# A change to a kernel

A Trainium2 kernel in raw Bass. Each change is traced through the code before it is run; then its result is given, and at the end why.

## The inputs

From the reference program:

~~~python
D_MODEL = 1024
BATCH = 1
SEQ = 256
DEPTH = 2
CHUNK = 64
Q_BLOCK = 128
D_MIX = D_MODEL
N_GROUPS = 4
GROUP_WIDTH = D_MIX // N_GROUPS
HEAD_DIM = 64
GROUP_HEADS = GROUP_WIDTH // HEAD_DIM
MLA_Q_LORA = D_MODEL // 4
MLA_KV_LORA = D_MODEL // 8
MLA_NOPE = HEAD_DIM
MLA_ROPE = HEAD_DIM // 2
MLA_V = HEAD_DIM
ROPE_BASE = 10000.0
DIFF_QK = HEAD_DIM // 2
IDX_HEADS = 8
IDX_DIM = 32
TOPK_MAX = 256
CONV_WIDTH = 3
NUM_BUCKETS = 32
MAX_DISTANCE = 128
N_BIAS_HEADS = 2 * GROUP_HEADS + GROUP_HEADS
NORM_EPS = 1e-6
NEG = -1e30
IN_COLS = sum(w for _, w in IN_SPLITS)
GRID_W = 64
CTX_LEN = 256
WIN_H = 8
WIN_W = 16
HD_A = 64
H_A = D_MODEL // 2 // HD_A
H_B = 4
DV_B = D_MODEL // 2 // H_B
DK_B = DV_B // 2
MLSTM_CHUNK = 64
HD_C = 128
H_C = D_MODEL // HD_C
KV_C = max(H_C // 4, 1)
ROPE_THETA = 10000.0
N_EXPERTS = 16
EXP_PER_GROUP = N_EXPERTS // N_GROUPS
TOP_K = 2
D_FF_EXPERT = D_MODEL // 2
N_EVEN = (DEPTH + 1) // 2
N_ODD = DEPTH // 2
D_MIX_2 = H_A * HD_A + H_B * DV_B
def setup_inputs(seed=0):
    out = dict(first_inputs(seed))
    for name, value in second_inputs(seed + 1).items():
        if name != "x":
            out[name + "_2"] = value
    return out
def setup_inputs(seed=0):
    import zlib
    import numpy as np
    out = dict(_drawn_inputs(seed))
    spreads = {}
    factors = {'mla_qa_g': 4.393,
     'mla_kva_g': 2.927,
     'na_q_norm_g_2': 4.927,
     'na_k_norm_g_2': 8.0,
     'na_rpb_2': 64.0,
     'gqa_q_norm_g_2': 8.0,
     'gqa_k_norm_g_2': 7.853}
    for name, (base, spread) in spreads.items():
        noise = np.random.default_rng([zlib.crc32(name.encode()), seed]).standard_normal(out[name].shape)
        drawn = base * np.exp(spread * noise) if base else spread * noise
        out[name] = __import__('jax').numpy.asarray(drawn.astype(out[name].dtype))
    for name, factor in factors.items():
        out[name] = (out[name] * factor).astype(out[name].dtype)
    return out
~~~

## The kernel

This version passes the check below. Parts that the changes do not touch are left out, as marked.

~~~python
import math
from contextlib import ExitStack
import numpy as np
import concourse.bass as bass
from concourse import mybir
F32 = mybir.dt.float32
ALU = mybir.AluOpType
ACT = mybir.ActivationFunctionType
AX = mybir.AxisListType.X
P = 128
D = 1024
KC = D // P
# ... lines 13 to 27 left out
NBUCKET, MAXDIST = 32, 128
# ... lines 29 to 31 left out
NAH = 8
EXPERTS = 16
FF = 512
RING = 6
SLOT = 2048
COLS, _o = {}, 0
for _n, _w in (("a_cq", 256), ("a_ckv", 128), ("a_krope", 32), ("a_gate", 256), ("b_q", 256), ("b_k", 256),
               ("b_v", 256), ("b_gate", 256), ("c_q", 256), ("c_k", 256), ("c_v", 256), ("c_qidx", 256),
               ("c_kidx", 32), ("c_widx", 8), ("c_gate", 256), ("d_b", 256), ("d_c", 256), ("d_h", 256),
               ("d_gate", 256)):
    COLS[_n] = _o
    _o += _w
CONST, _o = {}, 0
# ... lines 45 to 51 stand in the diff
ROW, _o = {}, 0
for _n, _w in (("norm_g", 16), ("final_g", 8), ("mix_g", 16), ("ffn_g", 16), ("c", 8), ("c_ctx", 8), ("qa_g", 4),
               ("kva_g", 2), ("conv", 12), ("subln", 2), ("na_q", 1), ("na_k", 1), ("gqa_q", 1), ("gqa_k", 1),
               ("ml_g", 4)):
    ROW[_n] = _o
    _o += _w
ROWS_A = _o
ADA_ROWS = DEPTH * 6 * KC
INPUTS = ["x", "norm_g", "w_in", "mla_qa_g", "mla_w_uq", "mla_kva_g", "mla_w_ukv", "diff_lambda", "diff_subln_g",
          "conv_w", "w_out", "rel_bias", "final_g", "c_2", "ctx_2", "c_ctx_2", "ada_w_2", "ada_b_2",
          "norm_mix_g_2", "norm_ffn_g_2", "even_w_in_2", "even_w_out_2", "na_q_norm_g_2", "na_k_norm_g_2",
          "na_rpb_2", "mlstm_gate_b_2", "mlstm_norm_g_2", "odd_w_in_2", "odd_w_out_2", "gqa_q_norm_g_2",
          "gqa_k_norm_g_2", "router_w_2", "router_b_2", "exp_w1_2", "exp_w3_2", "exp_w2_2"]
SEEN = [[[0], [0, 1], [0, 1, 2], [0, 1, 2, 3]], [[0, 1], [1], [0, 1, 2, 3], [0, 1, 3]]]
RANGES = [[(0, 1, 4), (1, 2, 4), (2, 3, 4)], [(0, 2, 4), (1, 0, 1), (1, 2, 4), (3, 2, 3)]]
def constants():
    t = np.zeros((P, CONST_W), np.float32)
    def put(name, a):
        lo, hi = CONST[name]
        t[:a.shape[0], lo:hi] = a
    i = np.arange(P)
    put("ident", np.eye(P))
# ... lines 74 to 79 stand in the diff
        if k % 32 < 16:
            r1[k + 16, k] = -1
        else:
            r1[k - 16, k] = 1
    put("rot1", r1)
    r2 = np.zeros((P, P))
    for k in range(0, P, 2):
        r2[k + 1, k] = -1
        r2[k, k + 1] = 1
    put("rot2", r2)
    put("halves", (i[:, None] // 64 == i[None, :] // 64))
    put("ones", np.ones((P, P)))
    put("late", 1e30 * (i[:, None] > i[None, :]))
    put("early", 1e30 * (i[:, None] < i[None, :]))
    diag = np.where((i[:, None] < 64) & (i[None, :] >= 64), NEG, 0.0)
    put("chunk", np.concatenate([diag, np.zeros((P, P)), diag], 1))
    pos = np.arange(S, dtype=np.float32)
    inv = (np.float32(10000.0) ** (-np.arange(16, dtype=np.float32) / np.float32(16))).astype(np.float32)
    ang = (pos[None, :] * inv[i % 16][:, None]).astype(np.float32)
    put("cos1", np.cos(ang))
    put("sin1", np.sin(ang))
    inv = (np.float32(10000.0) ** (-np.arange(32, dtype=np.float32) / np.float32(32))).astype(np.float32)
    at = np.stack([(np.arange(S) // GRID), (np.arange(S) % GRID)]).astype(np.float32)
    f = i // 2
    ang = (at[f // 32] * inv[f % 32][:, None]).astype(np.float32)
    put("cos2", np.cos(ang))
    put("sin2", np.sin(ang))
    rel = np.arange(3 * P) - (2 * P - 1)
    nb = NBUCKET // 2
    me = nb // 2
    n = np.abs(rel)
    nf = np.maximum(n, me).astype(np.float32)
    large = me + (np.log(nf / np.float32(me)) / np.float32(math.log(MAXDIST / me)) * np.float32(nb - me)).astype(np.int32)
    bucket = np.where(rel > 0, nb, 0) + np.where(n < me, n, np.minimum(large, nb - 1))
    put("bucket", np.arange(NBUCKET)[:, None] == bucket[None, :])
    put("rank", np.tile(EXPERTS - np.arange(EXPERTS), (P, 1)))
    window = np.zeros((32, GRID, P), np.float32)
    qc = i % GRID
    start = np.clip(qc - WIN // 2, 0, GRID - WIN)
# ... lines 119 to 123 left out
def build(nc, dr, const_d, window_d, out_d, bias_d, ada_d, xrow_d, yrow_d):
    with ExitStack() as ctx:
        def sb(name, shape):
            return ctx.enter_context(nc.sbuf_tensor(name, shape, F32))
        def sem(name):
            return ctx.enter_context(nc.semaphore(name))
# ... lines 130 to 146 left out
        neg_lam = sb("neg_lam", [P, DEPTH])
        rel_tab = sb("rel_tab", [32, 12])
        rpb_in = sb("rpb_in", [120, 31])
        rpb_t = sb("rpb_t", [32, 120])
        gate_b = sb("gate_b", [P, 16])
        router_b = sb("router_b", [P, EXPERTS])
        router_w = sb("router_w", [P, KC, 32])
        root = sb("root", [P, 2, T2])
        sub_g = sb("sub_g", [P, DEPTH])
        rstd = sb("rstd", [P, T2])
        probs = sb("probs", [P, 2, 512])
        probs_t = sb("probs_t", [P, 2, 512])
# ... lines 159 to 165 stand in the diff
            def take(*shape):
                n = int(np.prod(shape))
                lo = at[0]
                at[0] += n
                assert at[0] <= ARENA, at[0]
                v = arena[:, lo:lo + n]
                if len(shape) == 2:
                    v = v.rearrange("p (a b) -> p a b", a=shape[0])
                if len(shape) == 3:
                    v = v.rearrange("p (a b c) -> p a b c", a=shape[0], b=shape[1])
                return v
            return take
        def tile_of(d, i):
            return d[bass.ds(i * P, P), :]
        def cst(name, rows=P):
            lo, hi = CONST[name]
            return const[0:rows, lo:hi]
        ident = cst("ident")
# ... lines 184 to 207 left out
        rel_row = arena[0:12, ARENA - 3 * P:ARENA]
# ... lines 209 to 219 left out
        window = arena[0:32, ARENA - GRID * P:ARENA].rearrange("p (c q) -> p c q", c=GRID)
# ... lines 221 to 244 left out
        yo_t = t4(8, S)
        t5 = phase()
        h_tok = t5(4, D)
        y_two = t5(4, D)
        x_rows = t5(D)
        xg_t = t5(KC, P)
        silu_t, act_s = t5(FF), t5(FF)
        act_t = t5(4, P)
        y_rows = t5(D)
        score, sel, pick, work = (t5(4, EXPERTS) for _ in range(4))
        spread = t5(4, EXPERTS)
        row_f = t5(2, 4)
        part = t5(2, 4)
# ... lines 258 to 263 stand in the diff
        top = t5(4)
        top2 = t5(4)
        out_tok = arena[:, 0:NB * D].rearrange("p (b d) -> p b d", b=NB)
        row_of = ctx.enter_context(nc.sbuf_tensor("row_of", [P, 2, 4], mybir.dt.uint32))
        most_i = ctx.enter_context(nc.sbuf_tensor("most_i", [P, DEPTH], mybir.dt.int32))
        zeros = h_t[:, 3 * D:4 * D]
        FAM = ("proj", "score", "turn", "outp")
        bank = {f: [ctx.enter_context(nc.psum_tensor(f"ps_{f}{i}", [P, 512], F32)) for i in range(2)] for f in FAM}
        filled = {f: sem(f"{f}_filled") for f in FAM}
        drained = {f: sem(f"{f}_drained") for f in FAM}
        ring_loaded = [sem(f"ring_loaded{i}") for i in range(RING)]
        setup_loaded = sem("setup_loaded")
        later_loaded = sem("later_loaded")
# ... lines 277 to 310 left out
        head_sq_ready = sem("head_sq_ready")
        head_ready = sem("head_ready")
        gate_abs_ready = sem("gate_abs_ready")
        gate_soft_ready = sem("gate_soft_ready")
        gate_ready = sem("gate_ready")
        scan_ready = sem("scan_ready")
        wgt_ready = sem("wgt_ready")
        wgt_masked = sem("wgt_masked")
        chosen_ready = sem("chosen_ready")
        row_ready = sem("row_ready")
        zeros_ready = sem("zeros_ready")
        zeroed = sem("zeroed")
        scattered = sem("scattered")
# ... lines 324 to 329 stand in the diff
            for n in ("zeros", "zeroed", "weights", "x", "pe", "act", "dve", "stored"))
        stream = []
        def k_cols(w, c0, n, k=KC):
            return w.rearrange("(k p) n -> p k n", p=P)[:, :, c0:c0 + n]
        def slot_view(buf, k, n, base=0):
            return ring[:, buf, base:base + k * n].rearrange("p (k n) -> p k n", k=k)
        def add(*parts):
            stream.append(parts)
        PROJ1 = [("a_cq", 256), ("a_ckv", 160), ("c_kidx", 40), ("c_qidx", 256), ("b_q", 256), ("b_k", 256),
                 ("b_v", 256), ("a_gate", 256), "uq", "ukv", ("b_gate", 256), ("c_q", 256), ("c_k", 256),
                 ("c_v", 256), ("c_gate", 256), ("d_b", 256), ("d_c", 256), ("d_h", 256), ("d_gate", 256)]
        for l in range(DEPTH):
# ... lines 342 to 382 left out
        TILES = [T2 // P, S // P]
# ... lines 384 to 386 left out
        SETUP = [(x_in[:, 1], dr["x"].rearrange("o (b p) d -> (o p) b d", p=P)),
# ... lines 388 to 407 left out
        SETUP_A = 16 * len(SETUP)
# ... lines 409 to 419 left out
        def _(pe):
            use = {f: 0 for f in FAM}
            slot = [0]
            def claim(f):
# ... lines 424 to 427 left out
                return bank[f][k % 2]
            def weights():
                n = slot[0]
                pe.wait_ge(ring_loaded[n % RING], landed[n])
                return n % RING
            def done_with(f):
                slot_end[slot[0]] = (filled[f], use[f])
                slot[0] += 1
            def got(f, k):
                pe.wait_ge(drained[f], k)
            def chain(out, pairs, ready=None):
                for i, (w, a) in enumerate(pairs):
                    if ready:
                        ready(i)
                    last = pe.matmul(out, w, a, start=(i == 0), stop=(i == len(pairs) - 1))
                return last
            def feature_major(h, n, t0=0, ready=None):
                buf = weights()
                w = slot_view(buf, KC, 256)
                if n == S:
                    b = claim("proj")
                    for c in range(2):
                        last = chain(b[:, c * S:(c + 1) * S],
                                     [(w[:, k, c * P:(c + 1) * P], h[:, k, t0:t0 + n]) for k in range(KC)],
                                     ready if c == 0 else None)
                    last.then_inc(filled["proj"], 1)
                else:
                    for c in range(2):
                        b = claim("proj")
                        chain(b[:, 0:n], [(w[:, k, c * P:(c + 1) * P], h[:, k, t0:t0 + n]) for k in range(KC)]
# ... lines 458 to 472 left out
            def norm(h, n):
# ... lines 474 to 477 left out
                def pairs(lo, hi):
                    for q in range(lo, hi):
                        pe.wait_ge(sq_ready, base + q + 1)
                        for k in (2 * q, 2 * q + 1):
                            last = pe.matmul(b[:, 0:n], cst("ones"), h[:, k, :], start=(k == 0), stop=(k == KC - 1))
# ... lines 483 to 498 left out
            pe.wait_ge(setup_loaded, SETUP_A)
# ... lines 500 to 510 left out
            def later_setup():
                pe.wait_ge(later_loaded, SETUP_B)
                b = claim("proj")
                pe.matmul(b[0:12, 0:3 * P], rel_tab[:, :], cst("bucket", 32), start=True, stop=True
# ... lines 515 to 524 left out
            def modulation():
                b = claim("proj")
                for half in range(2):
# ... lines 528 to 532 left out
                    if half == 0:
                        ada_n[0] += 1
                        last.then_inc(ada_used, 1)
                        slot_end[slot[0]] = (ada_used, ada_n[0])
                        slot[0] += 1
# ... lines 538 to 576 left out
            for l in range(DEPTH):
# ... lines 578 to 600 left out
                if l == 0:
                    pe.wait_ge(bias_loaded, 16)
                    for h in range(0, 12, 2):
                        b = claim("proj")
                        chain(b[:, :], [(cst("flip"), shifted[:, h * S:(h + 2) * S])]).then_inc(filled["proj"], 1)
# ... lines 606 to 608 left out
                pe.matmul(b[:, 0:S], cst("rot1"), ckv_kr[:, 1, :], start=True, stop=True).then_inc(filled["outp"], 1)
                pe.wait_ge(lora_sq_ready, l + 1)
                b = claim("proj")
                chain(b[:, 0:S], [(cst("ones"), lora_sq[:, k, :]) for k in range(2)])
                chain(b[:, S:2 * S], [(cst("ones"), lora_sq[:, 2, :])]).then_inc(filled["proj"], 1)
# ... lines 614 to 655 left out
                pe.matmul(b[:, 0:S], cst("rot1"), qr_raw, start=True, stop=True).then_inc(filled["outp"], 1)
# ... lines 657 to 677 left out
                for h in range(HEADS):
                    def scores(h=h):
                        p0, r0 = 64 * (h % 2), 32 * h
                        block_scores([qn_t[p0:p0 + 64, h // 2, :], qrot[r0:r0 + 32, :]],
                                     [kn_t[p0:p0 + 64, h // 2, :], krot[r0:r0 + 32, :]], [table(cst("chunk"))])
# ... lines 683 to 705 left out
                chain(b[:, :], [(cst("halves"), o_sq)]).then_inc(filled["proj"], 1)
# ... lines 707 to 731 left out
            def head_sums(sel, buf):
# ... lines 733 to 735 left out
                chain(b[:, :], [(cst(sel), buf[:, (head_n[0] - 1) % 2, :])]).then_inc(filled["proj"], 1)
# ... lines 737 to 823 left out
            def running_max(i):
# ... lines 825 to 827 left out
                tri = cst("early" if d else "late").unsqueeze(1).to_broadcast([P, 4, P])
# ... lines 829 to 874 left out
            def experts(l):
                n = T2 if l == 0 else S
                t0 = T2 - n
# ... lines 878 to 886 left out
                for t in range(n // P):
# ... lines 888 to 892 left out
                    if t == 0:
                        got("proj", k_logit)
                        b = claim("proj")
                        for u in range(n // P):
                            last = pe.matmul(b[:, u * EXPERTS:(u + 1) * EXPERTS], logit_t[:, u * P:(u + 1) * P],
                                             cst("quarters"), start=True, stop=True)
                        last.then_inc(filled["proj"], 1)
                        mark["router", l] = use["proj"]
                mark["h_tok", l] = use["proj"]
                pe.wait_ge(chosen_ready, l + 1)
                b = claim("score")
                ne = n // P * EXPERTS
                chosen = spread[:, 0:n // P, :].rearrange("p b e -> p (b e)")
                chain(b[:, 0:ne], [(cst("before"), chosen)])
                chain(b[:, ne:2 * ne], [(cst("ones"), chosen)]).then_inc(filled["score"], 1)
                m = moe[l] = {**use, "slot": slot[0]}
                p0, s0, t0, o0, n0 = m["proj"], m["score"], m["turn"], m["outp"], m["slot"]
                m["ends"] = [("proj", p0 + 1, 1)] * 2 + [("score", s0 + 1, 2)] * 2 + [("outp", o0 + 1, 2), ("outp", o0 + 2, 2)]
                for c, (f, v, per) in enumerate(m["ends"]):
                    slot_end[n0 + RING * (EXPERTS - 1) + c] = (filled[f], v + per * (EXPERTS - 1))
                def weights_of(e, c):
# ... lines 914 to 921 stand in the diff
                            last = pe.transpose(b[:, j * P:(j + 1) * P], x_rows[:, (4 * q + j) * P:(4 * q + j + 1) * P], ident)
                        last.then_inc(filled["turn"], 1)
                def hidden(e, f, c):
                    b = bank[f][m[f] % 2]
                    for q in range(2):
                        w = weights_of(e, c + q)
                        for k in range(4):
                            last = pe.matmul(b[:, :], xg_t[:, 4 * q + k, :], w[:, k, :],
                                             start=(q + k == 0), stop=(q + k == 4))
                    last.then_inc(filled[f], 1)
                def gate(e):
                    pe.wait_ge(drained["turn"], t0 + 2 + 2 * e)
                    pe.wait_ge(drained["proj"], p0 + e)
                    hidden(e, "proj", 0)
                def act_turned(e):
                    pe.wait_ge(drained["score"], s0 + 1 + 2 * e)
                    b = bank["score"][(s0 + 1) % 2]
                    for j in range(4):
                        last = pe.transpose(b[:, j * P:(j + 1) * P], act_s[:, j * P:(j + 1) * P], ident)
                    last.then_inc(filled["score"], 1)
                def output(e):
                    pe.wait_ge(drained["score"], s0 + 2 + 2 * e)
                    for q in range(2):
                        w = weights_of(e, 4 + q)
                        pe.wait_ge(drained["outp"], o0 + q - 1 + 2 * e)
                        chain(bank["outp"][(o0 + q) % 2][:, :], [(act_t[:, k, :], w[:, k, :]) for k in range(4)]
# ... lines 948 to 954 stand in the diff
                with pe.Fori(1, EXPERTS - 1) as e:
                    gate(e)
                    act_turned(e - 1)
                    hidden(e, "score", 2)
                    rows_turned(e + 1)
                    output(e - 1)
                e = EXPERTS - 1
                gate(e)
                act_turned(e - 1)
                hidden(e, "score", 2)
                output(e - 1)
                act_turned(e)
# ... lines 967 to 970 left out
                slot[0] += RING * EXPERTS
# ... lines 972 to 975 left out
                with pe.If(pe.value_load(most_i[0:1, l:l + 1], min_val=0, max_val=n) > P):
                    wv = [slot_view((n0 + c) % RING, 4, FF) for c in range(RING)]
                    def tile(i, first=False):
                        pe.wait_ge(of_weights[l], 96 + 96 * i)
                        pe.wait_ge(of_x[l], 16 + 16 * i)
                        for q in range(2):
                            for j in range(4):
                                last = pe.transpose(bank["turn"][q][:, j * P:(j + 1) * P],
                                                    x_rows[:, (4 * q + j) * P:(4 * q + j + 1) * P], ident)
                        last.then_inc(of_pe[l], 1)
                        pe.wait_ge(of_dve[l], 1 + 3 * i)
                        for f, c in (("proj", 0), ("score", 2)):
                            last = chain(bank[f][0][:, :], [(xg_t[:, k, :], wv[c + k // 4][:, k % 4, :]) for k in range(KC)])
                        last.then_inc(of_pe[l], 1)
                        pe.wait_ge(of_dve[l], 2 + 3 * i)
                        for j in range(4):
                            last = pe.transpose(bank["score"][1][:, j * P:(j + 1) * P], act_s[:, j * P:(j + 1) * P], ident)
                        last.then_inc(of_pe[l], 1)
                        pe.wait_ge(of_dve[l], 3 + 3 * i)
                        if not first:
                            pe.wait_ge(of_act[l], 2 * i)
                        for q in range(2):
                            last = chain(bank["outp"][q][:, :], [(act_t[:, k, :], wv[4 + q][:, k, :]) for k in range(4)])
                        last.then_inc(of_pe[l], 1)
                    tile(0, True)
                    with pe.Fori(1, more) as i:
                        tile(i)
                for t in range(n // P):
                    pe.wait_ge(mixed, 4 * l + t + 1)
                    for c in range(0, KC, 4):
                        b = claim("turn")
                        for j in range(4):
                            last = pe.transpose(b[:, j * P:(j + 1) * P], h_tok[:, t, (c + j) * P:(c + j + 1) * P], ident)
# ... lines 1009 to 1013 left out
            for c in range(6):
# ... lines 1015 to 1028 left out
                chain(b[:, :], [(cst("rot2"), raw[:, c % 2, :])]).then_inc(filled["outp"], 1)
# ... lines 1030 to 1063 left out
        def _(act):
            use = {f: 0 for f in FAM}
            steps = [0]
            def take(f):
# ... lines 1068 to 1070 left out
                return bank[f][k % 2]
            def step(ins):
                steps[0] += 1
                ins.then_inc(scalar_step, 1)
                act.wait_ge(scalar_step, steps[0])
# ... lines 1076 to 1081 left out
            def squares(h, t0, n, wait):
                for q in range(4):
                    act.wait_ge(*wait(q))
                    act.activation(h[:, 2 * q:2 * q + 2, :], x_t[:, 2 * q:2 * q + 2, t0:t0 + n], ACT.Square
                                   ).then_inc(sq_ready, 1)
            def rms_root(n):
                evac(root[:, 0, 0:n], ACT.Sqrt, n, scale=1.0 / D, bias=EPS)
            for dst, src in SETUP:
                act.dma_start(dst, src).then_inc(setup_loaded, 16)
# ... lines 1091 to 1121 left out
            for l in range(DEPTH):
# ... lines 1123 to 1134 left out
                act.activation(widx.rearrange("p a b -> p (a b)"), b[:, S:S + 16], ACT.Copy, scale=IDX_SCALE
# ... lines 1136 to 1141 left out
                act.activation(root[:, 0, 0:S], b[:, 0:S], ACT.Sqrt, scale=1.0 / 256, bias=EPS)
                act.activation(root[:, 0, S:2 * S], b[:, S:2 * S], ACT.Sqrt, scale=1.0 / 128, bias=EPS
                               ).then_inc(drained["proj"], 1)
                evac(bq_t, scale=DIFF_SCALE)
# ... lines 1146 to 1156 left out
                evac(qn_t, scale=MLA_SCALE)
                evac(qr_raw, n=S, scale=MLA_SCALE)
# ... lines 1159 to 1161 left out
                evac(sq_t, scale=DSA_SCALE)
# ... lines 1163 to 1178 left out
                evac(root[:, 0, :], ACT.Sqrt, scale=1.0 / 64, bias=EPS)
# ... lines 1180 to 1190 left out
            def shift(h, l, which, n):
                for c in range(KC):
                    xn[0] += 1
                    act.wait_ge(xn_ready, xn[0])
                    for i, s in enumerate((1, 0) if n == T2 else (0,)):
                        v = h[:, c, i * S:(i + 1) * S]
                        ins = act.activation(v, v, ACT.Identity, scale=gain[:, l, which, s, c:c + 1],
# ... lines 1198 to 1203 left out
            def head_root(i, width, scale=True):
                if i >= 2:
                    act.wait_ge(head_ready, i - 1)
                evac(root[:, i % 2, :], ACT.Sqrt, scale=1.0 / width if scale else 1.0, bias=EPS if scale else EPS * width)
# ... lines 1208 to 1225 left out
            step(act.activation(g_soft, g_abs, ACT.Exp, scale=-1.0))
# ... lines 1227 to 1234 left out
            for c in range(2):
                evac(mq_t[:, c, :], scale=64 ** -0.5)
# ... lines 1237 to 1250 left out
            act.activation(col[:, :, 1, :], bv[:, :, 1, :], ACT.Exp, scale=-1.0).then_inc(drained["proj"], 1)
# ... lines 1252 to 1260 left out
            def weights(i):
# ... lines 1262 to 1267 left out
                for j, lo, hi in RANGES[d]:
                    ins = act.activation(wgt[:, j, lo * P:hi * P], b[:, lo * P:hi * P], ACT.Exp, scale=-1.0,
# ... lines 1270 to 1272 left out
                for j in range(4):
                    ins = act.activation(wgt[:, j, j * P:(j + 1) * P], b[:, j * P:(j + 1) * P], ACT.Exp, scale=-1.0,
# ... lines 1275 to 1289 left out
            def experts(l, wait):
# ... lines 1291 to 1296 left out
                for t in range(n // P):
                    for c in range(0, D, 512):
                        evac(h_tok[:, t, c:c + 512])
# ... lines 1300 to 1304 left out
                def silu(e, first=False):
# ... lines 1306 to 1308 left out
                    act.activation(silu_t, bank["proj"][p0 % 2][:, :], ACT.Silu).then_inc(drained["proj"], 1)
                def rows_out(e, first=False):
                    if not first:
                        act.wait_ge(y_stored, stored0 + 16 * e)
                    for q in range(2):
                        act.wait_ge(filled["outp"], o0 + q + 1 + 2 * e)
                        act.activation(y_rows[:, q * 512:(q + 1) * 512], bank["outp"][(o0 + q) % 2][:, :], ACT.Copy
                                       ).then_inc(drained["outp"], 1)
                    act.wait_ge(drained["outp"], o0 + 2 + 2 * e)
                    act.dma_start(tile_of(yrow_d, e), y_rows).then_inc(y_stored, 16)
# ... lines 1319 to 1321 left out
                with act.Fori(2, EXPERTS) as e:
# ... lines 1323 to 1328 left out
                more = (TILES[l] - 1) * EXPERTS
                with act.If(act.value_load(most_i[0:1, l:l + 1], min_val=0, max_val=n) > P):
                    act.wait_ge(y_stored, stored0 + 16 * EXPERTS)
                    def tile(i, first=False):
                        act.wait_ge(of_pe[l], 2 + 4 * i)
                        act.activation(silu_t, bank["proj"][0][:, :], ACT.Silu).then_inc(of_act[l], 1)
                        act.wait_ge(of_pe[l], 4 + 4 * i)
                        if not first:
                            act.wait_ge(of_stored[l], 16 * i)
                        act.activation(y_rows[:, 0:512], bank["outp"][0][:, :], ACT.Copy)
                        act.activation(y_rows[:, 512:D], bank["outp"][1][:, :], ACT.Copy).then_inc(of_act[l], 1)
                        act.wait_ge(of_act[l], 2 + 2 * i)
                        act.dma_start(tile_of(yrow_d, EXPERTS + i), y_rows).then_inc(of_stored[l], 16)
# ... lines 1342 to 1347 stand in the diff
            shift(h2, 1, 0, T2)
            for c in range(6):
                b = take("proj")
                if c >= 2:
                    act.wait_ge(head_ready, 12 + c - 1)
                head_square(b[:, :], g_sq)
                row = ROW["gqa_q" if c < 4 else "gqa_k"]
                act.activation(raw[:, c % 2, :], b[:, :], ACT.Identity, scale=vec[:, row:row + 1]
                               ).then_inc(drained["proj"], 1)
                head_root(12 + c, P, c >= 4)
            for t in (0, 2):
                evac(gv[:, t:t + 2, :])
            for _ in range(16):
# ... lines 1361 to 1363 left out
        def _(dve):
            use = {f: 0 for f in FAM}
            steps = [0]
            def take(f):
# ... lines 1368 to 1370 left out
                return bank[f][k % 2]
            def step(ins):
                steps[0] += 1
                ins.then_inc(vector_step, 1)
                dve.wait_ge(vector_step, steps[0])
# ... lines 1376 to 1380 left out
                return dve.tensor_copy(out, src).then_inc(drained["turn"], 1)
# ... lines 1382 to 1387 left out
            dve.wait_ge(setup_loaded, SETUP_A)
# ... lines 1389 to 1419 left out
            def attention(units):
                n = len(units)
                base = unit[0]
                for i in range(n + 2):
                    if 1 <= i <= n:
                        regions, maps, nk, _, scale = units[i - 1]
# ... lines 1426 to 1431 left out
                        if maps == 2:
                            step(dve.tensor_scalar(inv[:, par, 2:4], inv[:, par, 2:4], scale, None, ALU.mult))
# ... lines 1434 to 1456 left out
            def rotate(dst, src, b, ready):
                step(dve.tensor_tensor(dst, src, cst("cos1"), ALU.mult))
                dve.tensor_tensor(rstd[:, 0:S], b[:, 0:S], cst("sin1"), ALU.mult).then_inc(drained["outp"], 1)
# ... lines 1460 to 1462 left out
            for l in range(DEPTH):
# ... lines 1464 to 1480 left out
                for t in range(NB):
                    kn = (t + 1) * P
                    lo = 0 if t == 0 else P
                    for g in range(4):
                        idx_n += 1
                        dve.wait_ge(drained["score"], mark["score0", l] + idx_n - 8 * l)
                        for j in range(2):
                            first = g == 0 and j == 0
                            ins = dve.scalar_tensor_tensor(out=index[:, lo:lo + kn],
                                                           in0=relu[:, (idx_n - 1) % 2, j * kn:(j + 1) * kn],
                                                           scalar=widx[:, t, g + 4 * j:g + 4 * j + 1],
                                                           in1=cst("chunk")[:, lo:lo + kn] if first else index[:, lo:lo + kn],
# ... lines 1493 to 1684 left out
            def experts(l):
                n = T2 if l == 0 else S
                nb = n // P
# ... lines 1688 to 1690 left out
                sc, se, pk, wk = (t[:, 0:nb, :] for t in (score, sel, pick, work))
                g4 = lambda t: t.rearrange("p b (g e) -> p (b g) e", g=4)
                step(dve.tensor_tensor(se, sc, router_b[:, :].unsqueeze(1).to_broadcast([P, nb, EXPERTS]), ALU.add))
                ps = pair[:, 0:4 * nb, :]
# ... lines 1695 to 1698 left out
                gr, gp = group[:, 0:nb, :], gpick[:, 0:nb, :]
                step(dve.tensor_reduce(gr.rearrange("p b g -> p (b g)"), ps, AX, ALU.max))
                tp, tq = top[:, 0:nb], top2[:, 0:nb]
                rank = cst("rank")
                def first_largest(src, out, w):
                    bc = lambda t: t.unsqueeze(2).to_broadcast([P, nb, w])
                    rk = rank[:, EXPERTS - w:EXPERTS].unsqueeze(1).to_broadcast([P, nb, w])
                    step(dve.tensor_reduce(tp, src, AX, ALU.max))
                    step(dve.tensor_tensor(out, src, bc(tp), ALU.is_equal))
                    step(dve.tensor_tensor(out, out, rk, ALU.mult))
                    step(dve.tensor_reduce(tp, out, AX, ALU.max))
                    step(dve.tensor_tensor(out, out, bc(tp), ALU.is_equal))
                first_largest(gr, gp, 4)
                gb = gp.rearrange("p b g -> p (b g)").unsqueeze(2).to_broadcast([P, 4 * nb, 4])
                step(dve.tensor_tensor(g4(wk), g4(se), gb, ALU.mult))
                step(dve.tensor_scalar(gp, gp, -1.0, 1e30, ALU.add, ALU.mult))
                step(dve.tensor_tensor(g4(wk), g4(wk), gb, ALU.add))
                first_largest(wk, pk, EXPERTS)
                step(dve.scalar_tensor_tensor(out=wk, in0=pk, scalar=GONE, in1=wk, op0=ALU.mult, op1=ALU.add))
                first_largest(wk, se, EXPERTS)
                sp = spread[:, 0:nb, :]
                dve.tensor_tensor(sp, pk, se, ALU.add).then_inc(chosen_ready, 1)
                one, two = part[:, 0, 0:nb], part[:, 1, 0:nb]
                step(dve.tensor_tensor(wk, pk, sc, ALU.mult))
                step(dve.tensor_reduce(one, wk, AX, ALU.add))
                step(dve.tensor_tensor(wk, se, sc, ALU.mult))
                step(dve.tensor_reduce(two, wk, AX, ALU.add))
                step(dve.tensor_tensor(tp, one, two, ALU.add))
                step(dve.reciprocal(tq, tp))
                step(dve.tensor_tensor(part[:, :, 0:nb], part[:, :, 0:nb], tq.unsqueeze(1).to_broadcast([P, 2, nb]), ALU.mult))
                m = moe[l]
                p0, s0, t0, o0 = m["proj"], m["score"], m["turn"], m["outp"]
                b = take("score")
                in_block = lambda t: b[:, (nb + t) * EXPERTS:(nb + t + 1) * EXPERTS]
                step(dve.memset(wk[:, 0, :], 0.0))
                for t in range(1, nb):
                    step(dve.tensor_tensor(wk[:, t, :], wk[:, t - 1, :], in_block(t - 1), ALU.add))
# ... lines 1736 to 1741 stand in the diff
                    step(dve.tensor_scalar(sc, wk, float(s * P), float(FIRST - P), ALU.is_ge, ALU.mult))
                    step(dve.tensor_tensor(rw, rw, sc, ALU.add))
                wk = rw
                step(dve.tensor_tensor(pk, pk, wk, ALU.mult))
                step(dve.tensor_reduce(row_f[:, 0, 0:nb], pk, AX, ALU.add))
                step(dve.tensor_tensor(se, se, wk, ALU.mult))
                dve.tensor_reduce(row_f[:, 1, 0:nb], se, AX, ALU.add).then_inc(drained["score"], 1)
# ... lines 1749 to 1754 stand in the diff
                        dve.tensor_copy(xg_t[:, 4 * q:4 * q + 4, :].rearrange("p c t -> p (c t)"),
                                        bank["turn"][(t0 + q) % 2][:, :]).then_inc(drained["turn"], 1)
                def product(e):
                    dve.wait_ge(drained["proj"], p0 + 1 + e)
                    dve.wait_ge(filled["score"], s0 + 1 + 2 * e)
                    dve.tensor_tensor(act_s, silu_t, bank["score"][s0 % 2][:, :], ALU.mult).then_inc(drained["score"], 1)
                def product_turned(e):
                    dve.wait_ge(filled["score"], s0 + 2 + 2 * e)
                    dve.tensor_copy(act_t.rearrange("p c t -> p (c t)"), bank["score"][(s0 + 1) % 2][:, :]
                                    ).then_inc(drained["score"], 1)
                rows_in(0)
                product(0)
                rows_in(1)
                with dve.Fori(1, EXPERTS - 1) as e:
# ... lines 1769 to 1778 left out
                more = (TILES[l] - 1) * EXPERTS
                with dve.If(dve.value_load(most_i[0:1, l:l + 1], min_val=0, max_val=n) > P):
                    with dve.Fori(0, more) as i:
                        dve.wait_ge(of_pe[l], 1 + 4 * i)
                        dve.tensor_copy(xg_t[:, 0:4, :].rearrange("p c t -> p (c t)"), bank["turn"][0][:, :])
                        dve.tensor_copy(xg_t[:, 4:8, :].rearrange("p c t -> p (c t)"), bank["turn"][1][:, :]
                                        ).then_inc(of_dve[l], 1)
                        dve.wait_ge(of_pe[l], 2 + 4 * i)
                        dve.wait_ge(of_act[l], 1 + 2 * i)
                        dve.tensor_tensor(act_s, silu_t, bank["score"][0][:, :], ALU.mult).then_inc(of_dve[l], 1)
                        dve.wait_ge(of_pe[l], 3 + 4 * i)
                        dve.tensor_copy(act_t.rearrange("p c t -> p (c t)"), bank["score"][1][:, :]
# ... lines 1791 to 1797 stand in the diff
                    lo = T2 - n + t * P
                    s = 1 if lo < S else 0
                    for c in range(0, KC, 4):
                        b = take("turn")
                        for j in range(4):
                            ins = dve.scalar_tensor_tensor(out=x_t[:, c + j, lo:lo + P], in0=b[:, j * P:(j + 1) * P],
                                                           scalar=mod[:, l, 5 * KC + c + j, s:s + 1],
                                                           in1=x_t[:, c + j, lo:lo + P], op0=ALU.mult, op1=ALU.add)
                        ins.then_inc(drained["turn"], 1)
            experts(0)
            normalise(h2, T2)
            cos2 = cst("cos2").unsqueeze(1).to_broadcast([P, 2, S])
            sin2 = cst("sin2").unsqueeze(1).to_broadcast([P, 2, S])
            for c in range(6):
# ... lines 1812 to 1821 left out
                else:
                    lat = slice(S, T2)
                    dve.tensor_tensor(rs[:, lat], b[:, lat], cst("sin2"), ALU.mult).then_inc(drained["outp"], 1)
                    dve.wait_ge(drained["outp"], use["outp"])
                    step(dve.tensor_tensor(r[:, lat], r[:, lat], cst("cos2"), ALU.mult))
# ... lines 1827 to 1848 left out
        def _(pool):
# ... lines 1850 to 1854 left out
            for l in range(DEPTH):
# ... lines 1856 to 1860 left out
                if l == 0:
                    pool.memset(zeros, 0.0).then_inc(zeros_ready, 1)
                    pool.wait_ge(zeros_ready, 1)
                    first = xrow_d[0:FIRST, :].rearrange("(e r) d -> r e d", e=EXPERTS)
# ... lines 1865 to 1879 left out
            for l in range(DEPTH):
                n = T2 if l == 0 else S
                nb, more = n // P, (TILES[l] - 1) * EXPERTS
                m = moe[l]
                pool.wait_ge(row_ready, l + 1)
                pool.wait_ge(drained["proj"], mark["h_tok", l])
                with pool.If(pool.value_load(most_i[0:1, l:l + 1], min_val=0, max_val=n) > P):
                    pool.memset(y_two[:, 0, :], 0.0).then_inc(of_zeros[l], 1)
                    pool.wait_ge(of_zeros[l], 1)
                    with pool.Fori(0, more) as i:
                        pool.dma_start(tile_of(xrow_d, EXPERTS + i), y_two[:, 0, :]).then_inc(of_zeroed[l], 16)
                    pool.wait_ge(of_zeroed[l], 16 * more)
                for t in range(nb):
                    for c in range(2):
# ... lines 1894 to 1901 stand in the diff
                    pool.wait_ge(filled["turn"], m["turn"] + 2 * EXPERTS)
                    pool.dma_start(x_rows, tile_of(xrow_d, EXPERTS)).then_inc(of_x[l], 16)
                    with pool.Fori(1, more) as i:
                        pool.wait_ge(of_pe[l], 4 * i)
                        pool.dma_start(x_rows, tile_of(xrow_d, EXPERTS + i)).then_inc(of_x[l], 16)
                    pool.wait_ge(of_stored[l], 16 * more)
                pool.wait_ge(y_stored, 16 * EXPERTS * (l + 1))
                def gather(rows):
                    for t in range(nb):
                        for c, dst in enumerate((h_tok, y_two)):
                            pool.indirect_dma_start(dst[:, t, :], None, rows,
                                                    bass.IndirectOffsetOnAxis(ap=row_of[:, c, t:t + 1], axis=0)
                                                    ).then_inc(gathered[t], 16)
                with pool.If(pool.value_load(most_i[0:1, l:l + 1], min_val=0, max_val=n) > P):
                    gather(yrow_d[0:TILES[l] * FIRST, :])
                with pool.If(pool.value_load(most_i[0:1, l:l + 1], min_val=0, max_val=n) <= P):
                    gather(yrow_d[0:FIRST, :])
        @block.sync
        def _(sp):
            def load(buf, part):
                (base, k, n), src = part
                sp.dma_start(slot_view(buf, k, n, base), src).then_inc(ring_loaded[buf], 16)
            def free(n, e=None):
                if n < RING:
                    return
# ... lines 1927 to 1932 stand in the diff
                    for part in entry:
                        load(n % RING, part)
                    continue
                l, m = moe_l, moe[moe_l]
                moe_l += 1
                def expert_load(c, e, done):
                    w = dr[("exp_w1_2", "exp_w3_2", "exp_w2_2")[c // 2]][l]
                    w = w[bass.ds(e, 1)].rearrange("e (k p) n -> p (e k) n", p=P)
                    q = c % 2
                    src = w[:, 4 * q:4 * q + 4, :] if c < 4 else w[:, :, q * FF:(q + 1) * FF]
                    r = (n + c) % RING
                    sp.dma_start(slot_view(r, 4, FF), src).then_inc(done or ring_loaded[r], 16)
                def next_load(c, e):
                    f, v, per = m["ends"][c]
                    sp.wait_ge(filled[f], v - per + per * e)
# ... lines 1948 to 1956 left out
                with sp.Fori(2, EXPERTS) as e:
# ... lines 1958 to 1963 left out
                sp.wait_ge(row_ready, l + 1)
                more = (TILES[l] - 1) * EXPERTS
                with sp.If(sp.value_load(most_i[0:1, l:l + 1], min_val=0, max_val=T2 if l == 0 else S) > P):
                    sp.wait_ge(filled["outp"], m["outp"] + 2 * EXPERTS)
                    for s in range(TILES[l] - 1):
# ... lines 1969 to 1971 left out
                        with sp.Fori(1 if s == 0 else 0, EXPERTS) as e:
                            sp.wait_ge(of_pe[l], 4 * EXPERTS * s + 4 * e)
                            for c in range(RING):
                                expert_load(c, e, of_weights[l])
                    sp.wait_ge(of_pe[l], 4 * more)
            sp.wait_ge(drained["turn"], mark["out"])
            sp.dma_start(out_d.rearrange("o (b p) d -> (o p) b d", p=P), out_tok).then_inc(out_stored, 16)
            sp.wait_ge(out_stored, 16)
def kernel(**inputs):
# ... lines 1981 to 1984 left out
    arrays = {f"in_{n}": np.ascontiguousarray(inputs[n]) for n in INPUTS}
# ... lines 1986 to 1992 left out
    rows = [nc.dram_tensor(n, (EXPERTS * T2, D), F32, kind="Internal").ap() for n in ("expert_in", "expert_out")]
# ... lines 1994 to 1996 left out
~~~

## The check

Each version is built for the chip and then run in the instruction-level simulator with its race detector on. The run must end, and the outputs must be finite and agree with the reference within bounds. A version can fail by a data race, a semaphore race, a deadlock, NaN or inf, wrong values, a read of memory that it has not written, or a refusal by the build. The simulator fills memory that was never written with NaN and refuses most reads of bytes that still belong to an earlier tile.

## Change 1, to the kernel above

~~~diff
--- before.py
+++ after.py
@@ -45,7 +45,7 @@
 for _n, _w in (("ident", P), ("rot1", P), ("rot2", P), ("halves", P), ("ones", P), ("late", P), ("early", P),
                ("chunk", 3 * P), ("cos1", S), ("sin1", S), ("cos2", S), ("sin2", S), ("bucket", 3 * P),
                ("rank", EXPERTS), ("flip", P), ("before", P), ("base", EXPERTS),
-               ("quarters", EXPERTS)):
+               ("quarters", EXPERTS), ("slot", P)):
     CONST[_n] = (_o, _o + _w)
     _o += _w
 CONST_W = _o
@@ -74,6 +74,7 @@
     put("flip", np.eye(P)[::-1])
     put("before", (i[:, None] < i[None, :]))
     put("quarters", (i[:, None] % 32 == np.arange(EXPERTS)[None, :]))
+    put("slot", np.tile(np.arange(1, P + 1), (P, 1)))
     put("base", np.tile(np.arange(EXPERTS) * P, (P, 1)))
     r1 = np.zeros((P, P))
     for k in range(P):
@@ -159,7 +160,7 @@
         negmax = sb("negmax", [P, 2, 4])
         total = sb("total", [P, 2, 4])
         inv = sb("inv", [P, 2, 4])
-        ARENA = 20600
+        ARENA = 20400
         arena = sb("arena", [P, ARENA])
         def phase():
             at = [0]
@@ -258,6 +259,8 @@
         most = t5(1)
         logit_t = y_two[:, 0, 0:T2]
         count = t5(EXPERTS)
+        first_place = t5(4)
+        pick_first = t5(4, P)
         pair = t5(16, 6)
         group = t5(4, 4)
         gpick = t5(4, 4)
@@ -324,6 +327,8 @@
         x_loaded = sem("x_loaded")
         y_stored = sem("y_stored")
         gathered = [sem(f"gathered{t}") for t in range(4)]
+        first_ready = sem("first_ready")
+        weighted = sem("weighted")
         mixed = sem("mixed")
         of_zeros, of_zeroed, of_weights, of_x, of_pe, of_act, of_dve, of_stored = (
             [sem(f"of_{n}{l}") for l in range(2)]
@@ -914,8 +919,17 @@
                     r = (n0 + c) % RING
                     pe.wait_ge(ring_loaded[r], landed[n0 + c] + 16 * e)
                     return slot_view(r, 4, FF)
+                def first_rows():
+                    pe.wait_ge(first_ready, l + 1)
+                    for q in range(2):
+                        b = bank["turn"][(t0 + q) % 2]
+                        for j in range(4):
+                            c = (4 * q + j) * P
+                            last = chain(b[:, j * P:(j + 1) * P],
+                                         [(h_tok[:, t, c:c + P], pick_first[:, t, :]) for t in range(n // P)])
+                        last.then_inc(filled["turn"], 1)
                 def rows_turned(e):
-                    pe.wait_ge(x_loaded, 16 * EXPERTS * l + 16 + 16 * e)
+                    pe.wait_ge(x_loaded, 16 * (EXPERTS - 1) * l + 16 * e)
                     for q in range(2):
                         b = bank["turn"][(t0 + q) % 2]
                         for j in range(4):
@@ -948,7 +962,7 @@
                               ).then_inc(filled["outp"], 1)
                 for f in FAM:
                     got(f, m[f])
-                rows_turned(0)
+                first_rows()
                 gate(0)
                 hidden(0, "score", 2)
                 rows_turned(1)
@@ -1342,6 +1356,10 @@
                     tile(0, True)
                     with act.Fori(1, more) as i:
                         tile(i)
+                for t in range(n // P):
+                    act.wait_ge(gathered[t], 32 * l + 32)
+                    act.activation(h_tok[:, t, :], h_tok[:, t, :], ACT.Identity, scale=part[:, 0, t:t + 1]
+                                   ).then_inc(weighted, 1)
             experts(0, lambda q: (drained["outp"], mark["x_even"] - 6 + 2 * q))
             squares(h2, 0, T2, lambda q: (drained["turn"], mark["moe_done", 0]))
             rms_root(T2)
@@ -1736,6 +1754,8 @@
                 step(dve.tensor_tensor(count, wk[:, nb - 1, :], in_block(nb - 1), ALU.add))
                 step(dve.tensor_tensor(wk, wk, b[:, 0:nb * EXPERTS].rearrange("p (b e) -> p b e", b=nb), ALU.add))
                 step(dve.tensor_reduce(most, count, AX, ALU.max))
+                step(dve.scalar_tensor_tensor(out=first_place[:, 0:nb], in0=wk[:, :, 0], scalar=1.0, in1=spread[:, 0:nb, 0],
+                                              op0=ALU.add, op1=ALU.mult))
                 rw = spread[:, 0:nb, :]
                 step(dve.tensor_tensor(rw, wk, cst("base").unsqueeze(1).to_broadcast([P, nb, EXPERTS]), ALU.add))
                 for s in range(1, TILES[l]):
@@ -1749,6 +1769,9 @@
                 dve.wait_ge(drained["score"], s0)
                 step(dve.tensor_copy(most_i[:, l:l + 1], most))
                 dve.tensor_copy(row_of[:, :, 0:nb], row_f[:, :, 0:nb]).then_inc(row_ready, 1)
+                for t in range(nb):
+                    ins = dve.tensor_scalar(pick_first[:, t, :], cst("slot"), first_place[:, t:t + 1], None, ALU.is_equal)
+                ins.then_inc(first_ready, 1)
                 def rows_in(e):
                     for q in range(2):
                         dve.wait_ge(filled["turn"], t0 + q + 1 + 2 * e)
@@ -1791,7 +1814,7 @@
                                         ).then_inc(of_dve[l], 1)
                 for t in range(nb):
                     dve.wait_ge(gathered[t], 32 * l + 32)
-                    step(dve.tensor_scalar(h_tok[:, t, :], h_tok[:, t, :], part[:, 0, t:t + 1], None, ALU.mult))
+                    dve.wait_ge(weighted, 4 * l + t + 1)
                     dve.scalar_tensor_tensor(out=h_tok[:, t, :], in0=y_two[:, t, :], scalar=part[:, 1, t:t + 1],
                                              in1=h_tok[:, t, :], op0=ALU.mult, op1=ALU.add).then_inc(mixed, 1)
                 for t in range(nb):
@@ -1894,8 +1917,8 @@
                         pool.indirect_dma_start(xrow_d, bass.IndirectOffsetOnAxis(ap=row_of[:, c, t:t + 1], axis=0),
                                                 h_tok[:, t, :], None).then_inc(scattered, 16)
                 pool.wait_ge(scattered, 32 * (4 * l + nb))
-                pool.dma_start(x_rows, tile_of(xrow_d, 0)).then_inc(x_loaded, 16)
-                with pool.Fori(1, EXPERTS) as e:
+                pool.dma_start(x_rows, tile_of(xrow_d, 1)).then_inc(x_loaded, 16)
+                with pool.Fori(2, EXPERTS) as e:
                     pool.wait_ge(filled["turn"], m["turn"] + 2 * e)
                     pool.dma_start(x_rows, tile_of(xrow_d, e)).then_inc(x_loaded, 16)
                 with pool.If(pool.value_load(most_i[0:1, l:l + 1], min_val=0, max_val=n) > P):
@@ -1927,6 +1950,7 @@
                 v = slot_end[n - RING]
                 sp.wait_ge(v[0], v[1])
             moe_l = 0
+            sp.wait_ge(setup_loaded, SETUP_A)
             for entry, n in zip(stream, first_slot):
                 if entry != "moe":
                     free(n)
~~~

### Trace

1. The diff, hunk by hunk.
 - CONST gains "slot", 128 columns; `constants()` fills it with 1..128 on every partition.
 - ARENA goes from 20600 to 20400.
 - t5 gains `first_place` (4) and `pick_first` (4×128).
 - New semaphores `first_ready` and `weighted`.
 - PE: `first_rows()` builds expert 0's rows in the two "turn" banks; `rows_turned(e)` has a new `x_loaded` value; `first_rows()` replaces `rows_turned(0)`.
 - ACT: scales `h_tok` by `part[:, 0]`, incrementing `weighted`.
 - DVE: computes `first_place` and `pick_first`; the scaling step on `h_tok` becomes a wait on `weighted`.
 - Pool: loads tiles 1..15 in place of 0..15.
 - SP: waits for `setup_loaded` before its first load.

2. Space. Per partition, const grows by 512 bytes and the arena shrinks by 800, so SBUF use falls. Printed t5 columns: h_tok and y_two 8192; x_rows, xg_t, y_rows 3072; silu_t, act_s, act_t 1536; score to work 256; spread 64; row_f and part 16; most 1; count 16; pair, group, gpick 128; top and top2 8. That is 13289; with 516 new columns, 13805, under 20400. The other phases' totals, and what is live beside `window` (now columns 12208 to 20399) and `rel_row`, are in lines left out, so their fit is not decided here. Both views take their start from ARENA, so they stay inside the tensor.

3. Is `first_place` right? `in0=wk[:, :, 0]` is read after the step that adds `b[:, 0:nb * EXPERTS]`. So wk holds earlier blocks' counts plus the strict "before" count, a zero-based position. `spread` still holds `pk + se`, which is 0 or 1, because `rw` overwrites it only on the following step. So the value is position+1 for a token that chose expert 0, else 0. Position 0 gives 1, 127 gives 128, 128 gives 129. Against slots 1..128, a nonchosen token matches nothing, and a token at position 128 or beyond matches nothing and goes to the overflow tile. The operands are [P, nb] in SBUF, which VectorE accepts.

4. Are the DVE's own read-after-writes closed? `first_place` is written under `step`, which waits on `vector_step`. `spread` was written with `chosen_ready`; PE waits for that before the score matmuls, whose fill `take("score")` waits for, as far as its left-out body can be judged by its other uses. `cst("slot")` is in `const`, loaded with the setup that DVE awaits through `setup_loaded, SETUP_A`. `pick_first` takes 4 instructions in layer 0 and 2 in layer 1, with the increment on the last. The Trainium skill gives VectorE a strict FIFO queue, and a semaphore attached to an engine instruction fires at completion. No PE read precedes that increment.

5. `first_rows` arithmetic. In `chain`, the stationary operand is `h_tok[:, t, c:c + P]`, tokens by features, and the moving one is `pick_first[:, t, :]`, tokens by slots. The result is features by slots, the layout that the transposes of `x_rows` gave. q=0 takes c=0,128,256,384; q=1 takes 512..896. This matches `xg_t[:, 4 * q:4 * q + 4]`. Layer 0 sums four blocks and layer 1 two. Empty slots get zero. The values of `h_tok` are ordinary finite activations, and each filled slot has exactly one weight of 1.

6. Do four groups in one bank spoil one another? The skill's PSUM page says a first matmul clears written-bits over the whole bank on its quadrants, but not data. Group j=0 has its stop before j=1 starts, and so on to j=3, so no open partial sum loses its bits. Each group fills 128 disjoint columns, 512 in all. Bank reuse: `got(f, m[f])` precedes it for all families, so both turn banks are drained. The fills are t0+1 and t0+2, which DVE's `rows_in(0)` awaits.

7. Who orders PE's reads of `h_tok`? ACT writes them by `evac(h_tok...)`, and `mark["h_tok", l] = use["proj"]` equals `m["proj"]` since no proj claim intervenes in the printed lines. `got("proj", m["proj"])` therefore covers them. The later gather into `h_tok` waits `y_stored, 16 * EXPERTS * (l + 1)`, which includes expert 0's output, itself after the turn fills. The scatter only reads `h_tok`, so running beside PE is harmless.

8. `x_loaded`. Each layer now makes 15 increments of 16, or 240. Layer 0: e=1 waits 16, e=2 waits 32, e=8 waits 128, e=15 waits 240. Layer 1: e=1 waits 256, e=15 waits 480. Pool loads tile 1 first; tile e waits `filled["turn"], m["turn"] + 2 * e`, the point at which expert e-1 has been turned. For e=2 that is t0+4: two fills by `first_rows`, two by expert 1. The last, e=15, needs t0+30. Only one load is in flight against each wait. The overflow's `2 * EXPERTS` also still counts 32 fills.

9. Does PE starting ahead of the scatter lose an order? The old wait on tile 0 also implied zeroing and scatter were finished. Expert 0 now writes xg_t, silu_t, act_s, act_t and y_rows, none of which the scatter touches; its output goes to `yrow_d`, not `xrow_d`. Expert 1 still waits on a load after `scattered`. On the DVE side, `row_ready` precedes the new comparisons, which wait on nobody, so no cycle forms with PE's `first_ready, l + 1`.

10. ACT's weighting. Reads of `h_tok` wait `gathered[t], 32 * l + 32`: two gathers of 16 per layer, full count in both layers. `part` is normalised under `step` before `row_ready`, which Pool awaits before it can gather; so the gather's semaphore carries that order to ACT. `weighted` becomes 1..4 in layer 0 and 5, 6 in layer 1; DVE waits 4l+t+1, namely 1..4 and 5, 6. DVE retains its `gathered` wait for `y_two`. An in-place Identity with a [P, 1] SBUF scale is legal on ScalarE. Could ACT wait before a store that the gather needs? The lines stand after the overflow `If` and the last `rows_out` should lie in 1323 to 1328, left out but before this loop; stores thus precede the wait. Layer 1 rewrites `part` only after DVE has passed the `weighted` waits.

11. SP's wait. The setup DMAs are issued by ACT at its start, `act.dma_start(dst, src).then_inc(setup_loaded, 16)`, with no printed dependence on SP. SETUP_A is 16 times their number, the value PE also awaits. This delays the ring but makes no cycle on the printed lines.

12. Weighing. No printed place yields a fault. The riskiest new access is PE's reading `h_tok` through `pick_first`; `got("proj", m["proj"])` and `pe.wait_ge(first_ready, l + 1)` close it. The residual risk is the smaller ARENA against phases in unprinted lines. The forecast is a pass.

Verdict before the run: it passes the check (chance of passing: 84 in 100).

### Result

The version passed the check.

## Why change 1 passed

A near version failed with a semaphore race:

~~~text
SemaphoreRace: SP (I-8474) waits for semaphore $114 setup_loaded >= 32, which can be met by Activation (I-4482) (incremented it to 16), Activation (I-4483) (incremented it to 32) and also by Activation (I-4500) (incremented it to 304), Activation (I-4501) (incremented it to 320): on hardware the wait may pass after either.
~~~

From that version to this one:

~~~diff
--- before.py
+++ after.py
@@ -1951,5 +1951,5 @@
                 sp.wait_ge(v[0], v[1])
             moe_l = 0
-            sp.wait_ge(setup_loaded, 2 * 16)
+            sp.wait_ge(setup_loaded, SETUP_A)
             for entry, n in zip(stream, first_slot):
                 if entry != "moe":
~~~

The easiest place to break is the new SP wait on `setup_loaded`. ACT issues every entry of SETUP with `act.dma_start(dst, src).then_inc(setup_loaded, 16)`, all on one semaphore, and no wait between the issues is printed. The line that keeps it right is `sp.wait_ge(setup_loaded, SETUP_A)`, with `SETUP_A = 16 * len(SETUP)`: no proper subset of the printed increments reaches that total, so only all the loads together can meet it.

The near version differs in that one line, `2 * 16`. Its message says that a threshold of 32 can be met by I-4482 and I-4483, and also by I-4500 and I-4501, counted to 304 and 320. The Trainium skill's DMA page gives the cause: two DMAs in flight on one semaphore fill each other's count, since each DMA's engines finish independently. A partial threshold over loads that nothing orders therefore names no particular loads.

The rule is from the message and that page: a wait on a semaphore shared by DMAs in flight must count every increment that is ordered neither after the wait nor after the increments it counts. PE and DVE already wait for SETUP_A. The other new counts are also exact: `x_loaded` is waited on with one tile load in flight, and `gathered[t]` for the full 32 per layer.

On a chip. No chip run of this version is shown, and a pass in the simulator leaves that open.

The trace in hindsight. The forecast was right. Step 11 touched the deciding line: it gives SETUP_A as 16 times the number of setup DMAs. It tested the wait only for a cycle, however, and never asked whether a different set of loads could meet it; step 12 ranked the `pick_first` read as the riskiest access. Steps 2 and 12 left the fit of the other arena phases to unprinted lines, step 4 leaned on the unprinted body of `take`, and step 10 on the unprinted place of the last `rows_out`; the pass settles these for the simulator.

To carry over. When a change adds a wait on a semaphore that several DMAs in flight increment, check that the threshold counts every increment that is ordered neither after the wait nor after the increments it counts, and not only that the wait can be reached without a cycle.
